# A change to a kernel

A Trainium2 kernel in raw Bass. Each change is traced through the code before it is run; then its result is given, and at the end why.

## The inputs

From the reference program:

~~~python
D_MODEL = 2048
BATCH = 1
SEQ = 256
DEPTH = 1
HEAD_DIM = 128
N_ATTN_HEADS = 8
ATTN_WIDTH = N_ATTN_HEADS * HEAD_DIM
N_CONV_GROUPS = 8
CONV_CH = N_CONV_GROUPS * HEAD_DIM
MIX_WIDTH = ATTN_WIDTH + CONV_CH
IN_COLS = 3 * ATTN_WIDTH + 2 * CONV_CH
CONV_K = 31
MOBA_BLOCK = 256
MOBA_TOPK = 3
Q_CHUNK = 128
D_FF = -(-8 * D_MODEL // (3 * 256)) * 256
N_MOD = 6
RMS_EPS = 1e-6
LN_EPS = 1e-5
NEG_INF = -1e30
CTX_LEN = 256
GRID_W = 64
N_MIXERS = 3
MIXER_NA = 0
MIXER_GMLP = 1
MIXER_CONV = 2
NA_HEADS = 16
HEAD_DIM_2 = D_MODEL // NA_HEADS
WIN_H = 8
WIN_W = 16
QROWS = 2
GM_WIDTH = 2 * D_MODEL
GM_GROUPS = 16
GM_GROUP_DIM = GM_WIDTH // GM_GROUPS
GM_CHUNK = 128
FFN_DIM = 5504
EPS = 1e-6
_drawn_inputs = setup_inputs
def setup_inputs(seed=0):
    out = dict(first_inputs(seed))
    for name, value in second_inputs(seed + 1).items():
        if name != "x":
            out[name + "_2"] = value
    return out
def setup_inputs(seed=0):
    import zlib
    import numpy as np
    out = dict(_drawn_inputs(seed))
    spreads = {}
    factors = {'mix_pre_g': 8.0,
     'mix_post_g': 8.0,
     'conv_b': 5.942,
     'conv_ln_g': 8.0,
     'conv_ln_b': 8.0,
     'ffn_pre_g': 7.252,
     'ffn_post_g': 8.0,
     'norm_mix_g_2': 8.0,
     'b_ada_2': 3.362,
     'na_q_g_2': 8.0,
     'na_k_g_2': 8.0,
     'na_rpb_2': 8.0,
     'ffn_conv_b_2': 42.974,
     'norm_ffn_g_2': 8.0}
    for name, (base, spread) in spreads.items():
        noise = np.random.default_rng([zlib.crc32(name.encode()), seed]).standard_normal(out[name].shape)
        drawn = base * np.exp(spread * noise) if base else spread * noise
        out[name] = __import__('jax').numpy.asarray(drawn.astype(out[name].dtype))
    for name, factor in factors.items():
        out[name] = (out[name] * factor).astype(out[name].dtype)
    return out
~~~

## The kernel

This version passes the check below. Parts that the changes do not touch are left out, as marked.

~~~python
from contextlib import ExitStack
import concourse.bass as bass
from concourse import mybir
F32 = mybir.dt.float32
F32R = mybir.dt.float32r
ALU = mybir.AluOpType
ACT = mybir.ActivationFunctionType
AX = mybir.AxisListType.X
P = 128
D = 2048
KD = D // P
SEQ = 256
NT = SEQ // P
HD = 128
C = 512
GH = C // HD
TILE = 1024
RING = 4
CT = KD * C // TILE
H1 = 8
TAPS = 31
FF1 = 5632
# ... lines 23 to 38 left out
T_FF1 = T_OUT1 + 2 * KD
T_DOWN1 = T_FF1 + 2 * NCH * CT
T_QKV2 = T_DOWN1 + 2 * (FF1 // P)
T_OUT2 = T_QKV2 + 12 * CT
T_FF2 = T_OUT2 + 2 * KD
T_DOWN2 = T_FF2 + 2 * NCH * CT
T_END = T_DOWN2 + 2 * (FF2 // P)
UNITS = 2 * KD
def program(nc, ins, out):
    ctx = ExitStack()
    with ctx:
# ... lines 50 to 61 left out
        h_hi, h_lo = h_both[:, 0, :, :], h_both[:, 1, :, :]
# ... lines 63 to 67 left out
        acc0 = at("acc0", [P, D], 112 * KB)
        acc1 = at("acc1", [P, D], 120 * KB)
        ff = at("ff", [P, 48, SEQ], 128 * KB)
        hc_hi = at("hc_hi", [P, KD, SEQ], 144 * KB, F32R)
        hc_lo = at("hc_lo", [P, KD, SEQ], 160 * KB, F32R)
# ... lines 73 to 89 left out
        diag = at("diag", [P, 4, P], E + 24 * KB)
        ctx_n = [at("ctx_n0", [P, D], E + 8 * KB), at("ctx_n1", [P, D], E - 4 * KB)]
# ... lines 92 to 107 left out
        junk_h = at("junk_h", [P, TILE], E + 4 * KB)
        out_bufs = (at("gy_o", [P, NT, TILE], 144 * KB), at("scr_o", [P, NT, TILE], 168 * KB))
        down_bufs = (at("gy_d", [P, NT, TILE], 32 * KB), at("scr_d", [P, NT, TILE], 48 * KB))
        h_f = at("h_f", [P, 2, C], E + 20 * KB)
# ... lines 112 to 122 left out
        ident = at("ident", [P, P], S0)
        ones = at("ones", [P, P], S0 + 512)
# ... lines 125 to 129 left out
        cols = at("cols", [P, 10, KD], S0 + 4064)
        stat = at("stat", [P, 64], S0 + 4704)
# ... lines 132 to 136 left out
        ps = ctx.enter_context(nc.psum_tensor("ps", [P, 8, C], F32))
        table_d = nc.dram_tensor("rpb_table", (H2 * DR, GRID, LANES), F32, kind="Internal").ap()
        skew_d = nc.dram_tensor("rpb_skewed", (GRID, H2 * DR, GRID), F32, kind="Internal").ap()
        TABLE_PARTS = 8
        TABLE_ROWS = H2 * DR // TABLE_PARTS
        TABLE_DMAS = H2 + 2 * TABLE_PARTS + 1
        def sem(name):
            return ctx.enter_context(nc.semaphore(name))
# ... lines 145 to 147 left out
        tile_used = sem("tile_used")
# ... lines 149 to 158 left out
        ada_used = sem("ada_used")
# ... lines 160 to 171 left out
        tr_done = [sem(f"tr_done{i}") for i in range(2)]
        tr_free = [sem(f"tr_free{i}") for i in range(2)]
# ... lines 174 to 176 left out
        xn_ready = sem("xn_ready")
        hhi_ready = sem("hhi_ready")
        hlo_ready = sem("hlo_ready")
        sig_ready = sem("sig_ready")
        conv_step = sem("conv_step")
# ... lines 182 to 187 stand in the diff
        sq_ready = sem("sq_ready")
        sq_read = sem("sq_read")
        later_done = sem("later_done")
        half_read = sem("half_read")
        half_squares = sem("half_squares")
        x_half = sem("x_half")
# ... lines 194 to 209 left out
        x_ready = sem("x_ready")
        dve_step = sem("dve_step")
        act_step = sem("act_step")
# ... lines 213 to 219 stand in the diff
            m += n
        USE0 = {"a0": 0, "k1": 1, "gate1": 3, "qkv2": 3 + NCH, "gate2": 11 + NCH}
        USE1 = {"g": 0, "v1": 2, "up1": 4, "kc2": 4 + NCH, "up2": 8 + NCH}
        USE2 = {"a1": 0, "q1": 1, "ff1": 3, "qkv2": 3 + NCH}
        F_OUT1, F_DOWN1 = 0, KD
        F_OUT2 = F_DOWN1 + 2 * (FF1 // P)
        F_DOWN2 = F_OUT2 + KD
        ORDER1 = [*range(GH), *range(H1, KD), *range(GH, H1)]
        ORDER2 = list(range(KD))
# ... lines 229 to 234 stand in the diff
        PER_GROUP = 2 * GH
        CONV_ROUNDS = [(tap, 0, 4) for tap in range(TAPS)] + [(tap, 4, 6) for tap in range(TAPS)]
# ... lines 237 to 440 left out
            def link(ins_):
                steps[0] += 1
                ins_.then_inc(pool_step, 1)
                pool.wait_ge(pool_step, steps[0])
# ... lines 445 to 543 left out
        def _(act):
            steps = [0]
            def link(ins_):
                steps[0] += 1
                ins_.then_inc(act_step, 1)
                act.wait_ge(act_step, steps[0])
            def hi(T, j):
                s = j % RING
                act.wait_ge(raw_landed[s], T * (16 // RING) + 16 * (j // RING + 1))
                act.wait_ge(tile_used, T + j + 1)
                act.activation(w_hi[:, s, :], raw[:, s, :], ACT.Copy).then_inc(hi_ready, 1)
# ... lines 555 to 563 left out
            act.wait_ge(tr_done[0], 1)
            act.activation(cact[:, :], ps[:, 6, 0:48], ACT.Silu).then_inc(cact_ready, 1)
            act.activation(vecs[:, :], ps[:, 6, 0:112], ACT.Copy).then_inc(tr_free[0], 2)
            link(act.activation(stat[:, 63:64], ones[:, 0:1], ACT.Copy))
            def row_squares(ss, src, n, hold=None):
                if hold is not None:
                    act.wait_ge(*hold)
                act.activation(junk[:, :], src, ACT.Square, accum_out=stat[:, 32 + n % 4:33 + n % 4]).then_inc(ss_ready, 1)
# ... lines 572 to 595 stand in the diff
                row_squares(t, x[:, NT - 1 - t, :], t)
            act.wait_ge(tr_done[1], 1)
            act.activation(cvec[:, :], ps[:, 7, 0:24 + H1 * TAPS], ACT.Copy).then_inc(tr_free[1], 1)
            act.wait_ge(tr_done[1], 2)
            act.activation(fcw[:, :, :], ps[:, 7, 0:344].rearrange("p (t r) -> p t r", t=4), ACT.Copy).then_inc(tr_free[1], 1)
# ... lines 601 to 703 left out
            def half_stats(norm, phase, ts=(1, 0)):
                if norm is None:
                    return
                for t in ts:
                    if norm:
                        y = ps[:, 4 * t:4 * t + 2, :].rearrange("p b n -> p (b n)")
                        link(act.activation(junk_h[:, :], y, ACT.Square, accum_out=stat[:, 44 + t:45 + t]))
                        act.activation(stat[:, 46 + t:47 + t], stat[:, 44 + t:45 + t], ACT.Identity,
# ... lines 712 to 720 stand in the diff
                act.wait_ge(x_half, 2 * phase + 2 - t)
                link(act.activation(junk_h[:, :], x[:, t, 0:TILE], ACT.Square, accum_out=stat[:, 50 + t:51 + t]))
                link(act.activation(stat[:, 52 + t:53 + t], stat[:, 50 + t:51 + t], ACT.Identity,
                                    scale=1.0 / D, bias=eps_rms[:, :]))
            def x_stat(n, phase, t):
                act.wait_ge(x_ready, 2 * phase + 2 - t)
# ... lines 727 to 748 stand in the diff
                    stage_hi(o_first(m)[0], order[m])
            def out_rest(T0, order, norm, phase):
                act.activation(stat[:, 61:62], ones[:, 0:1], ACT.Sqrt)
# ... lines 752 to 759 left out
            for i in range(2):
# ... lines 761 to 801 left out
                for g in range(H1):
                    act.wait_ge(ln_ready, g // 2 + 1)
                    act.activation(ff[:, 8 + g, :], ff[:, 8 + g, :], ACT.Silu,
                                   scale=cvec[:, H1 + g:H1 + g + 1], bias=cvec[:, 2 * H1 + g:2 * H1 + g + 1])\
                        .then_inc(silu_done, 1)
                act.wait_ge(silu_done, H1)
                attention(PER_GROUP, M["att1"], NT, lambda h: slice(GH + h, GH + h + 1),
# ... lines 809 to 816 stand in the diff
                def one(m, k):
                    hi(T0, m)
# ... lines 819 to 863 left out
            for t in range(NT):
                act.dma_start(ctx_n[t][:, :], ins["ctx_2"][0, t * P:(t + 1) * P, :]).then_inc(ctx_landed, 16)
            def ctx_stats(o):
                if o == 4:
# ... lines 868 to 879 stand in the diff
                SQ = i * 3 + 1
                def squares(b, n):
                    act.wait_ge(sq_read, SQ + n)
                    act.activation(p_t[:, :, :], ps[:, 2 * b:2 * b + 2, :], ACT.Square).then_inc(sq_ready, 1)
                    act.wait_ge(head_ss, i * 3 + (n + 1))
                    act.activation(stat[:, 16:24], stat[:, 8:16], ACT.Sqrt, scale=1.0 / HD,
                                   bias=eps_rms[:, :]).then_inc(head_std, 1)
# ... lines 887 to 927 left out
            attention(3 * PER_GROUP + UNITS1, M["att2"], 2 * NT, lambda h: slice(3 * GH + h, 3 * GH + h + 1),
# ... lines 929 to 935 stand in the diff
                act.activation(z_of[pair][:, 0:groups, :], ps[:, 4 * pair:4 * pair + groups, SEQ:2 * SEQ], ACT.Copy)\
                    .then_inc(zlo_ready, 1)
            def middle_tap(pair, col, groups):
                for g in range(groups):
                    act.activation(conv_t[:, g, :], z_of[pair][:, g, :], ACT.Identity,
                                   scale=fcw[:, 1, bass.ds(col + g, 1)],
                                   bias=fcw[:, 3, bass.ds(col + g, 1)]).then_inc(cv_ready, 1)
# ... lines 943 to 981 left out
        def _(dve):
            steps = [0]
            def link(ins_, off=0):
                steps[0] += 1
                ins_.then_inc(dve_step, 1)
                dve.wait_ge(dve_step, off + steps[0])
            def lo(T, j):
                s = j % RING
                dve.wait_ge(hi_ready, T + (j + 1))
                dve.tensor_tensor(w_lo[:, s, :], raw[:, s, :], w_hi[:, s, :].bitcast(F32), ALU.subtract).then_inc(lo_ready, 1)
            def unit(n, k, half, vec, acc, then_ctx=None):
# ... lines 993 to 995 left out
                ins_ = dve.scalar_tensor_tensor(out=a, in0=ada[:, half, :], scalar=cact[:, bass.ds(k + vec * KD, 1)],
                                                in1=a, op0=ALU.mult, op1=ALU.add)
                if then_ctx is not None:
                    a2 = then_ctx[:, half * TILE:(half + 1) * TILE]
                    ins_ = dve.scalar_tensor_tensor(out=a2, in0=ada[:, half, :], scalar=cact[:, bass.ds(k + 2 * KD, 1)],
# ... lines 1001 to 1008 left out
            def clear(acc):
                dve.memset(acc[:, :], 0.0).then_inc(acc_clear, 1)
# ... lines 1011 to 1020 left out
            def gate_rows(M_, post=None):
                for c in range(4):
                    b = c % 2
                    dve.wait_ge(tr_done[b], M_ + c // 2 + 1)
                    dst = acc0[:, c * C:(c + 1) * C]
                    if post is not None:
                        ins_ = dve.tensor_tensor(dst, ps[:, 6 + b, :], post[:, c * C:(c + 1) * C], ALU.mult)
                    else:
                        ins_ = dve.tensor_copy(dst, ps[:, 6 + b, :])
                    ins_.then_inc(tr_free[b], 1)
            def rows_rstd(n):
                dve.wait_ge(std_ready, n + 1)
                r = stat[:, 40 + n % 4:41 + n % 4]
                link(dve.reciprocal(r, stat[:, 36 + n % 4:37 + n % 4]))
                return r
# ... lines 1036 to 1059 stand in the diff
            for n in range(8):
                e, t = n // 2, 1 - n % 2
# ... lines 1062 to 1065 left out
            def shift_of(q):
                b, m_ = sums_bank(q)
                idx, k = (1, 3)[q >= 8], sums_of(q)[1] * 4
# ... lines 1069 to 1230 left out
                def beside(u):
                    mixer_lo(T + 3 * CT + u + 3)
                    conv_sums(conv_rounds(u))
                    conv_taps()
# ... lines 1235 to 1237 left out
            def half_gated(norm, phase, bufs, ts=(1, 0)):
                gy = bufs[0]
                for t in ts:
                    if norm:
                        dve.wait_ge(half_squares, 2 * phase + 2 - t)
                    y = ps[:, 4 * t:4 * t + 2, :].rearrange("p b n -> p (b n)")
                    dve.tensor_tensor(gy[:, t, :], y, acc0[:, 0:TILE], ALU.mult).then_inc(half_read, 1)
                if not norm:
                    for t in ts:
# ... lines 1247 to 1281 stand in the diff
                    out_tile(T0, F0, order, m)
                    if m == KD + RING + 1:
                        half_gated(norm, phase, out_bufs)
                    units(m)
# ... lines 1286 to 1296 left out
            for g in range(0, H1, 2):
                dve.tensor_tensor(cv[:, g:g + 2, :], cv[:, g:g + 2, :], rstd_ln[:, :].unsqueeze(1).to_broadcast([P, 2, SEQ]),
                                  ALU.mult).then_inc(ln_ready, 1)
            def beside_out1(u):
                out_tile(T_OUT1, F_OUT1, ORDER1, BESIDE + 1 + u)
                if u in SC2_ATT:
                    scale_unit(SC2_LN + 2 + SC2_ATT.index(u))
            def later_sc2(m):
                if m in SC2_OUT:
                    scale_unit(SC2_LN + 2 + len(SC2_ATT) + m - SC2_OUT[0])
# ... lines 1307 to 1314 stand in the diff
                    for n in range(CT):
                        lo(T, n + 3)
                        units(i, n)
# ... lines 1318 to 1405 left out
            def d_g1_middle(m):
                if m in G1_MIDDLE:
                    u = G1_MIDDLE.index(m)
                    unit(UNITS * 8 + 8 + u, (8 + u) // 2, u % 2, 1, acc1)
            def d_bias(i, j):
                if j == 3:
# ... lines 1412 to 1431 stand in the diff
            QKV2_LINKS = 3 + 3 * PER_GROUP
            def qkv2(i, looped, shift=0, sec=0, following=True):
                T = T_QKV2 + i * (3 * CT)
                Mb = i * 7 + (M["qkv2"] + shift)
# ... lines 1436 to 1482 left out
            out_tile(T_OUT2, F_OUT2, ORDER2, BESIDE)
            softmax(3 * PER_GROUP + UNITS1, M["att2"], 2 * NT, bias_t, 3 * (32 * GH),
# ... lines 1485 to 1492 stand in the diff
            def z_sum(pair, i, groups=GH):
                dve.wait_ge(zlo_ready, 2 * i + (pair + 1))
                z = z_of[pair][:, 0:groups, :]
                dve.tensor_tensor(z, ps[:, 4 * pair:4 * pair + groups, 0:SEQ], z, ALU.add).then_inc(pair_free[pair], 1)
# ... lines 1497 to 1563 left out
                dve.wait_ge(ff_ready, 2 * NCH + 1)
            K = FF2 // P
# ... lines 1566 to 1572 stand in the diff
            pe.sem_inc(tile_used, RING)
            pe.sem_inc(ada_used, 2 + 4 * UNITS)
            pe.sem_inc(ut_done, 1)
            for s in pair_free:
                pe.sem_inc(s, 1)
# ... lines 1578 to 1594 stand in the diff
                            pe.matmul(o, hi_[:, k, a], wl, start=False, stop=False)
                            mm = pe.matmul(o, lo_[:, k, a], wh, start=False, stop=(k == KD - 1))
# ... lines 1597 to 1611 stand in the diff
                if j == 0:
                    pe.wait_ge(pair_free[pair], use + 1)
                for kk in range(2):
                    k = 2 * j + kk
                    for g in range(width // P):
# ... lines 1617 to 1620 left out
                        mm = pe.matmul(o, w_lo[:, s, a], h_hi[:, k, :], start=False,
                                       stop=(k == KD - 1 and (g % 2 == 1 or g == width // P - 1)))
                mm.then_inc(tile_used, 1)
            def wide_tile(T, j0, j, part, use, width=C):
                s = (j0 + j) % RING
                pe.wait_ge(lo_ready, T + (j0 + j + 1 + RING))
                if j == 0:
                    pe.wait_ge(pair_free[part], use + 1)
                for kk in range(2):
                    k = 2 * j + kk
                    for g in range(width // P):
                        a = slice(kk * width + g * P, kk * width + (g + 1) * P)
                        pe.matmul(ps[:, 4 * part + g, :].rearrange("p (a n) -> p a n", a=2), w_hi[:, s, a],
                                  h_both[:, :, k, :], start=(k == 0), stop=False)
                        mm = pe.matmul(ps[:, 4 * part + g, 0:SEQ], w_lo[:, s, a], h_hi[:, k, :], start=False,
                                       stop=(k == KD - 1))
                mm.then_inc(tile_used, 1)
# ... lines 1638 to 1650 left out
            def sum_columns(acc, m_, bank=6):
                for b in range(2):
                    bank_free(b, m_)
                    for k in range(8):
                        kk = 8 * b + k
                        mm = pe.matmul(ps[:, bank + b, k:k + 1], acc[:, kk * P:(kk + 1) * P], ones[:, 0:1],
                                       start=True, stop=True)
                    mm.then_inc(tr_done[b], 1)
            def sum_rows(m_, acc=acc0):
                for c in range(4):
                    b = c % 2
# ... lines 1662 to 1688 stand in the diff
            pe.wait_ge(vec_landed, 16 * 7)
            pe.transpose(ps[:, 6, 0:112], st_vec[:, :], ident[0:112, 0:112]).then_inc(tr_done[0], 2)
            def group(g):
                q, kg_ = g // 4, g % 4
                slot = slot_of(g)
                b, m_ = sums_bank(q)
                if kg_ == 0:
                    pe.wait_ge(tr_free[b], m_)
# ... lines 1697 to 1885 left out
            for g in range(H1):
                mm = pe.matmul(ps[:, 7, 0:SEQ], mean1[:, :], sq_ln[:, g * SEQ:(g + 1) * SEQ], start=(g == 0), stop=(g == H1 - 1))
            mm.then_inc(tr_done[1], 1)
            out_first(T_OUT1, F_OUT1, None, range(1, 2))
            attention(PER_GROUP, M["att1"], NT, qkv_written, lambda u: out_tile(T_OUT1, F_OUT1, BESIDE + u), tight=True)
            def second_scale():
                pe.wait_ge(half_read, 2)
                pe.wait_ge(half_squares, 2)
# ... lines 1894 to 1900 stand in the diff
                    for t in range(NT):
                        mm = pe.transpose(ps[:, bank + g // 2, (g % 2 * NT + t) * P:(g % 2 * NT + t + 1) * P],
                                          u_tok[:, t, g * P:(g + 1) * P], ident[:, :])
                mm.then_inc(ut_done, 1)
            def gate_up_1(start_, end):
                with pe.Fori(start_, end) as i:
                    T = T_FF1 + CT + i * (2 * CT)
                    def middle():
# ... lines 1909 to 1953 left out
            def first_scale():
                pe.wait_ge(ada_used, 2 + 8 * UNITS)
                pe.wait_ge(pair_free[2], USE2["ff1"] + NCH + 1)
# ... lines 1957 to 1959 left out
            K = FF1 // P
            down_phase(T_DOWN1, F_DOWN1, K, M["lat"], ((0, USE0["gate1"] + NCH), (2, USE2["ff1"] + NCH - 1)),
                       (1, USE1["up1"] + NCH),
# ... lines 1963 to 1975 stand in the diff
                def q_columns():
                    pe.wait_ge(pair_free[2], i * 2 + (USE2["qkv2"] + 2))
                    to_columns(nat_a, Mb)
                def k_columns():
                    pe.wait_ge(pair_free[0], i * 2 + (USE0["qkv2"] + 2))
# ... lines 1981 to 1983 left out
                def v_written():
# ... lines 1985 to 1991 stand in the diff
                              lambda u: chunk_tile(T, 3 * CT, u, [(*lat, 2, i * 2 + (USE2["qkv2"] + 2))]))
            with pe.Fori(0, 2) as i:
                qkv2(i)
            pe.wait_ge(ada_used, 2 + 10 * UNITS)
            sum_columns(acc1, M["b_sh2"])
            qkv2(2, 1)
            qkv2(3, 1, False)
            out_first(T_OUT2, F_OUT2, ((0, USE0["qkv2"] + 8), (2, USE2["qkv2"] + 8)), range(2))
            attention(3 * PER_GROUP + UNITS1, M["att2"], 2 * NT, none, lambda u: out_tile(T_OUT2, F_OUT2, BESIDE + u), tight=True)
# ... lines 2001 to 2007 stand in the diff
                sum_rows(M["b_g2"])
            for start_, end in ((0, 4), (4, 5), (5, NCH - 2)):
                with pe.Fori(start_, end) as i:
                    T = T_FF2 + CT + i * (2 * CT)
                    if start_ == 5:
                        for b in range(2):
                            pe.wait_ge(tr_free[b], M["end"])
# ... lines 2015 to 2028 left out
def kernel(**inputs):
# ... lines 2030 to 2034 left out
    for name in _INS:
        a = np.ascontiguousarray(inputs[name])
        arrays[f"in_{name}"] = a
        ins[name] = nc.dram_tensor(f"in_{name}", a.shape, mybir.dt.from_np(a.dtype), kind="ExternalInput").ap()
# ... lines 2039 to 2042 left out
~~~

## The check

Each version is built for the chip and then run in the instruction-level simulator with its race detector on. The run must end, and the outputs must be finite and agree with the reference within bounds. A version can fail by a data race, a semaphore race, a deadlock, NaN or inf, wrong values, a read of memory that it has not written, or a refusal by the build. The simulator fills memory that was never written with NaN and refuses most reads of bytes that still belong to an earlier tile. The race detector takes semaphore waits and drains, with what follows from them, as order. Queue order serves between TensorE's matmuls and transposes, except in the row-tile case below; on another engine it does not order a compute instruction's write after an earlier compute instruction's read, whatever the distance. It also counts as data races, when nothing orders them, two engines on one PSUM bank and 32-partition quadrant, reads included; two matmuls from different row tiles of one tiling mode into one bank and quadrant; and two Pool instructions in which different Q7 cores both read or both write the same 16 partitions, the cores being counted from each operand's start partition. A wait on an engine's compute instruction covers its earlier compute instructions. Most reads of SBUF or PSUM bytes last written under another tensor's name are refused, padding included.

## Change 1, to the kernel above

~~~diff
--- before.py
+++ after.py
@@ -182,6 +182,11 @@
         conv_prod = sem("conv_prod")
         conv_add = sem("conv_add")
         std_ready = sem("std_ready")
+        y_read = sem("y_read")
+        g1_sums = sem("g1_sums")
+        g1_read = sem("g1_read")
+        ctx_std = sem("ctx_std")
+        ctx_scaled = sem("ctx_scaled")
         head_ss = sem("head_ss")
         head_std = sem("head_std")
         dev_ready = sem("dev_ready")
@@ -213,7 +218,7 @@
         M, m = {}, 0
         for name, n in (("vec", 2), ("start", 8), ("a_g1", 4), ("a_sh2", 2), ("att1a", 4), ("a_sh2b", 2),
                         ("ln", 1), ("att1", 4), ("a_sc2", 1), ("x2", 4), ("a_g2", 2),
-                        ("b_sh1", 2), ("b_sc1", 2), ("lat", 4), ("ctx", 4), ("b_g1", 2),
+                        ("b_sh1", 2), ("b_sc1", 2), ("lat", 4), ("ctx", 4),
                         ("qkv2", 14), ("b_sh2", 1), ("qkv2b", 10), ("att2", 4), ("b_sc2", 1), ("x7", 4),
                         ("b_g2", 2), ("end", 0)):
             M[name] = m
@@ -229,6 +234,8 @@
         BESIDE = 3
         G1_MIDDLE = (44, 45, 46, 47, 50, 52, 54, 56, 57, 58)
         PH_OUT1, PH_DOWN1, PH_OUT2, PH_DOWN2 = range(4)
+        ROWS_TURN = ((1, 0), (1, 1), (0, 0), (0, 1), (1, 2), (0, 2), (1, 3), (0, 3))
+        ROWS_PLAIN = tuple((1 - o, e) for e in range(4) for o in range(NT))
         def down_parts(K):
             return K // 4, -(-K // 4) + 4
         UNITS1 = 16
@@ -572,24 +579,32 @@
                 act.wait_ge(ss_ready, ss + 1)
                 act.activation(stat[:, 36 + n % 4:37 + n % 4], stat[:, 32 + n % 4:33 + n % 4], ACT.Sqrt,
                                scale=1.0 / D, bias=eps_rms[:, :]).then_inc(std_ready, 1)
-            def modulated(n0, m_, e, idx):
-                for o in range(NT):
-                    t = NT - 1 - o
-                    n = n0 + 2 * e + o
-                    act.wait_ge(tr_done[t], m_ + e + 1)
-                    if n >= 2:
-                        act.wait_ge(hlo_ready, n - 1)
-                    for k in range(4):
-                        kk = 4 * e + k
-                        s = act.activation(h_f[:, o, k * P:(k + 1) * P], ps[:, 6 + t, k * P:(k + 1) * P], ACT.Identity,
-                                           scale=cols[:, idx, kk:kk + 1], bias=cols[:, idx + 1, kk:kk + 1])
-                    s.then_inc(tr_free[t], 1)
-            def first_chunk(T, n0, m_, idx, extra=lambda n: None):
-                modulated(n0, m_, 0, idx)
+            def modulated(n0, m_, s_, order, idx):
+                e, b, n = order[s_][1], 1 - s_ % 2, n0 + s_
+                act.wait_ge(tr_done[b], m_ + s_ // 2 + 1)
+                if n >= 2:
+                    act.wait_ge(hlo_ready, n - 1)
+                for k in range(4):
+                    kk = 4 * e + k
+                    s = act.activation(h_f[:, s_ % 2, k * P:(k + 1) * P], ps[:, 6 + b, k * P:(k + 1) * P], ACT.Identity,
+                                       scale=cols[:, idx, kk:kk + 1], bias=cols[:, idx + 1, kk:kk + 1])
+                s.then_inc(tr_free[b], 1)
+            def ctx_modulated(e):
+                for b in range(2):
+                    act.wait_ge(tr_done[b], M["ctx"] + e + 1)
+                    act.wait_ge(hlo_ready, 24 + 2 * e + b - 1)
+                    for k in range(2):
+                        kk = 4 * e + 2 * b + k
+                        s = act.activation(h_f[:, b, k * SEQ:(k + 1) * SEQ], ps[:, 6 + b, k * SEQ:(k + 1) * SEQ], ACT.Identity,
+                                           scale=cols[:, 6, kk:kk + 1], bias=cols[:, 7, kk:kk + 1])
+                    s.then_inc(tr_free[b], 1)
+            def first_chunk(T, n0, m_, idx):
+                for s_ in (0, 1):
+                    modulated(n0, m_, s_, ROWS_PLAIN, idx)
                 for n in range(CT):
                     if n < 3:
-                        modulated(n0, m_, n + 1, idx)
-                    extra(n)
+                        for s_ in (2 * n + 2, 2 * n + 3):
+                            modulated(n0, m_, s_, ROWS_PLAIN, idx)
                     hi(T, n + 3)
             act.wait_ge(x_landed, 16)
             for t in range(NT):
@@ -712,9 +727,10 @@
                                        scale=1.0 / D, bias=eps_rms[:, :]).then_inc(half_squares, 1)
                     else:
                         x_first(phase, t)
-            def y_stat(n, t):
+            def y_stat(n, t, phase):
                 y = ps[:, 4 * t + 2:4 * t + 4, :].rearrange("p b n -> p (b n)")
-                link(act.activation(junk_h[:, :], y, ACT.Square, accum_out=stat[:, 48 + t:49 + t]))
+                act.activation(junk_h[:, :], y, ACT.Square, accum_out=stat[:, 48 + t:49 + t]).then_inc(y_read, 1)
+                act.wait_ge(y_read, 2 * phase + 2 - t)
                 act.activation(stat[:, 36 + n % 4:37 + n % 4], stat[:, 48 + t:49 + t], ACT.Sqrt,
                                scale=1.0 / D, bias=stat[:, 46 + t:47 + t]).then_inc(std_ready, 1)
             def x_first(phase, t):
@@ -727,22 +743,37 @@
                 link(act.activation(junk_h[:, :], x[:, t, TILE:D], ACT.Square, accum_out=stat[:, 54 + t:55 + t]))
                 act.activation(stat[:, 36 + n % 4:37 + n % 4], stat[:, 54 + t:55 + t], ACT.Sqrt,
                                scale=1.0 / D, bias=stat[:, 52 + t:53 + t]).then_inc(std_ready, 1)
-            def boundary(n, phase, Tend, norm):
-                if norm:
-                    act.wait_ge(later_done, phase + 1)
-                    act.wait_ge(half_squares, 2 * phase + 2)
-                    y_stat(n, 1)
-                    x_first(phase, 1)
-                    act.wait_ge(tile_used, Tend + RING)
-                    y_stat(n + 1, 0)
-                    n += 2
+            def boundary(n, phase, Tend):
                 x_stat(n, phase, 1)
                 hi(Tend, 0)
-                if norm:
-                    x_first(phase, 0)
                 hi(Tend, 1)
                 x_stat(n + 1, phase, 0)
                 hi(Tend, 2)
+            def turn(n, phase, Tend, n0, m_, idx, beside=lambda n: None):
+                def rows(s_):
+                    modulated(n0, m_, s_, ROWS_TURN, idx)
+                act.wait_ge(later_done, phase + 1)
+                act.wait_ge(half_squares, 2 * phase + 2)
+                y_stat(n, 1, phase)
+                hi(Tend, 0)
+                x_first(phase, 1)
+                x_stat(n + 1, phase, 1)
+                act.wait_ge(tile_used, Tend + RING)
+                y_stat(n + 2, 0, phase)
+                hi(Tend, 1)
+                rows(0)
+                x_first(phase, 0)
+                rows(1)
+                hi(Tend, 2)
+                x_stat(n + 3, phase, 0)
+                hi(Tend, 3)
+                rows(2)
+                for j in range(5):
+                    rows(3 + j)
+                    hi(Tend, 4 + j)
+                for j in range(9, CT + 3):
+                    beside(j - 9)
+                    hi(Tend, j)
             def out_tile(T0, order, m):
                 hi(T0, m)
                 if m < KD:
@@ -809,8 +840,7 @@
                           lambda u: out_tile(T_OUT1, ORDER1, BESIDE + 1 + u), tight=True)
             act.wait_ge(o_used, UNITS1)
             out_rest(T_OUT1, ORDER1, True, PH_OUT1)
-            boundary(2, PH_OUT1, T_FF1, True)
-            first_chunk(T_FF1, 8, M["x2"], 2)
+            turn(2, PH_OUT1, T_FF1, 8, M["x2"], 2)
             FIRST_ROWS = (2, 3, 4)
             def down_phase(T0, F0, K, norm, phase, after_first, late=lambda o: None):
                 a, b = down_parts(K)
@@ -868,12 +898,17 @@
                     row_squares(2, ctx_n[1][:, :], 6, (ctx_landed, 16 * NT))
                 if o == 6:
                     row_squares(3, ctx_n[0][:, :], 7)
+                if o in (9, 11):
+                    t = int(o == 9)
+                    act.wait_ge(ctx_std, 2 - t)
+                    act.activation(ctx_n[t][:, :], ctx_n[t][:, :], ACT.Copy, scale=stat[:, 43 - t:44 - t]).then_inc(ctx_scaled, 1)
             def last_u():
                 columns_of_u(NCH - 1, 6)
                 act.wait_ge(pair_free[2], USE2["ff1"] + NCH + 1)
             down_phase(T_DOWN1, F_DOWN1, FF1 // P, True, PH_DOWN1, last_u, ctx_stats)
-            boundary(8, PH_DOWN1, T_QKV2, True)
-            first_chunk(T_QKV2, 16, M["lat"], 4, lambda n: modulated(24, M["ctx"], n - 4, 6) if n >= 4 else None)
+            turn(8, PH_DOWN1, T_QKV2, 16, M["lat"], 4, ctx_modulated)
+            for e in range(2, 4):
+                ctx_modulated(e)
             def qkv2(i, shift=0, following=True):
                 T = T_QKV2 + i * (3 * CT)
                 Mb = i * 7 + (M["qkv2"] + shift)
@@ -929,7 +964,7 @@
                       lambda u: out_tile(T_OUT2, ORDER2, BESIDE + 1 + u), tight=True)
             act.wait_ge(o_used, UNITS1 + 32)
             out_rest(T_OUT2, ORDER2, False, PH_OUT2)
-            boundary(12, PH_OUT2, T_FF2, False)
+            boundary(12, PH_OUT2, T_FF2)
             first_chunk(T_FF2, 32, M["x7"], 8)
             def z_low(pair, T, groups):
                 chunk_wait(T, (pair + 1) * CT)
@@ -1036,24 +1071,28 @@
             def make_diag(n, slot):
                 r = rows_rstd(n)
                 dve.tensor_scalar(diag[:, slot, :], ident[:, :], r, None, ALU.mult).then_inc(xn_ready, 1)
-            def split(n0, m_, e, hi_, lo_):
-                for o in range(NT):
-                    t = NT - 1 - o
-                    n = n0 + 2 * e + o
-                    f = h_f[:, o, :].rearrange("p (k n) -> p k n", k=4)
-                    at_ = (slice(None), slice(4 * e, 4 * e + 4), slice(t * P, (t + 1) * P))
-                    dve.wait_ge(tr_free[t], m_ + e + 1)
-                    dve.tensor_copy(hi_[at_], f).then_inc(hhi_ready, 1)
-                    dve.wait_ge(hhi_ready, n + 1)
-                    dve.tensor_tensor(lo_[at_], f, hi_[at_].bitcast(F32), ALU.subtract).then_inc(hlo_ready, 1)
-            def first_chunk(T, n0, m_, units, extra=lambda n: None):
-                split(n0, m_, 0, h_hi, h_lo)
+            def split(n, b, m_, at_, f, hi_, lo_):
+                dve.wait_ge(tr_free[b], m_)
+                dve.tensor_copy(hi_[at_], f).then_inc(hhi_ready, 1)
+                dve.wait_ge(hhi_ready, n + 1)
+                dve.tensor_tensor(lo_[at_], f, hi_[at_].bitcast(F32), ALU.subtract).then_inc(hlo_ready, 1)
+            def split_rows(n0, m_, s_, order):
+                t, e = order[s_]
+                split(n0 + s_, 1 - s_ % 2, m_ + s_ // 2 + 1, (slice(None), slice(4 * e, 4 * e + 4), slice(t * P, (t + 1) * P)),
+                      h_f[:, s_ % 2, :].rearrange("p (k n) -> p k n", k=4), h_hi, h_lo)
+            def split_ctx(e):
+                for b in range(2):
+                    k = 4 * e + 2 * b
+                    split(24 + 2 * e + b, b, M["ctx"] + e + 1, (slice(None), slice(k, k + 2), slice(0, SEQ)),
+                          h_f[:, b, :].rearrange("p (k n) -> p k n", k=2), hc_hi, hc_lo)
+            def first_chunk(T, n0, m_):
+                for s_ in (0, 1):
+                    split_rows(n0, m_, s_, ROWS_PLAIN)
                 for n in range(CT):
                     if n < 3:
-                        split(n0, m_, n + 1, h_hi, h_lo)
-                    extra(n)
+                        for s_ in (2 * n + 2, 2 * n + 3):
+                            split_rows(n0, m_, s_, ROWS_PLAIN)
                     lo(T, n + 3)
-                    units(n)
             dve.wait_ge(const_ready, 2)
             make_diag(0, 1)
             make_diag(1, 0)
@@ -1247,35 +1286,63 @@
                         dve.wait_ge(half_read, 2 * phase + 2 - t)
                         xt = x[:, t, 0:TILE]
                         dve.tensor_tensor(xt, xt, gy[:, t, :], ALU.add).then_inc(x_half, 1)
-            def update(t, phase, bufs, norm, n=0):
-                gy, scr = bufs
+            def gated(t, scr):
                 y = ps[:, 4 * t + 2:4 * t + 4, :].rearrange("p b n -> p (b n)")
-                if norm:
-                    r = rows_rstd(n)
-                    dve.wait_ge(half_read, 2 * phase + 2)
-                    xt = x[:, t, 0:TILE]
-                    dve.scalar_tensor_tensor(out=xt, in0=gy[:, t, :], scalar=r, in1=xt, op0=ALU.mult, op1=ALU.add)\
-                        .then_inc(x_half, 1)
-                    link(dve.scalar_tensor_tensor(out=scr[:, t, :], in0=y, scalar=r, in1=acc0[:, TILE:D],
-                                                  op0=ALU.mult, op1=ALU.mult))
-                else:
-                    link(dve.tensor_tensor(scr[:, t, :], y, acc0[:, TILE:D], ALU.mult))
+                return dve.tensor_tensor(scr[:, t, :], y, acc0[:, TILE:D], ALU.mult)
+            def update(t, phase, bufs):
+                scr = bufs[1]
+                link(gated(t, scr))
                 xt = x[:, t, TILE:D]
                 dve.tensor_tensor(xt, xt, scr[:, t, :], ALU.add).then_inc(x_ready, 1)
-            def boundary(n, phase, Tend, bufs, norm):
+            def boundary(n, phase, Tend, bufs):
                 dve.wait_ge(later_done, phase + 1)
-                update(1, phase, bufs, norm, n)
+                update(1, phase, bufs)
                 dve.wait_ge(tile_used, Tend + RING)
-                update(0, phase, bufs, norm, n + 1)
+                update(0, phase, bufs)
                 if phase == PH_DOWN2:
                     return
-                if norm:
-                    n += 2
                 make_diag(n, 1)
                 lo(Tend, 0)
                 make_diag(n + 1, 0)
                 lo(Tend, 1)
                 lo(Tend, 2)
+            def turn(n, phase, Tend, bufs, n0, m_, after=lambda: None, beside=lambda n: None):
+                gy, scr = bufs
+                def part(t, half, r):
+                    xt = x[:, t, half * TILE:(half + 1) * TILE]
+                    dve.scalar_tensor_tensor(out=xt, in0=(gy, scr)[half][:, t, :], scalar=r, in1=xt, op0=ALU.mult, op1=ALU.add)\
+                        .then_inc((x_half, x_ready)[half], 1)
+                def rows(s_):
+                    split_rows(n0, m_, s_, ROWS_TURN)
+                dve.wait_ge(later_done, phase + 1)
+                dve.wait_ge(half_read, 2 * phase + 2)
+                dve.wait_ge(y_read, 2 * phase + 1)
+                gated(1, scr)
+                r = rows_rstd(n)
+                part(1, 0, r)
+                part(1, 1, r)
+                lo(Tend, 0)
+                dve.wait_ge(tile_used, Tend + RING)
+                dve.wait_ge(y_read, 2 * phase + 2)
+                gated(0, scr)
+                make_diag(n + 1, 1)
+                r = rows_rstd(n + 2)
+                part(0, 0, r)
+                lo(Tend, 1)
+                rows(0)
+                part(0, 1, r)
+                rows(1)
+                lo(Tend, 2)
+                make_diag(n + 3, 0)
+                lo(Tend, 3)
+                rows(2)
+                for j in range(5):
+                    rows(3 + j)
+                    lo(Tend, 4 + j)
+                after()
+                for j in range(9, CT + 3):
+                    beside(j - 9)
+                    lo(Tend, j)
             def out_rest(T0, F0, order, norm, phase, units=lambda m: None):
                 units(BESIDE + PER_GROUP)
                 for m in range(BESIDE + 1 + PER_GROUP, 2 * KD):
@@ -1307,8 +1374,7 @@
             softmax(PER_GROUP, M["att1"], NT, causal, None, beside_out1, tight=True)
             out_rest(T_OUT1, F_OUT1, ORDER1, True, PH_OUT1, later_sc2)
             scale_cols(M["a_sc2"], 2, 64, 4)
-            boundary(2, PH_OUT1, T_FF1, out_bufs, True)
-            first_chunk(T_FF1, 8, M["x2"], lambda n: None)
+            turn(2, PH_OUT1, T_FF1, out_bufs, 8, M["x2"])
             def gate_up_1(start, end, units):
                 with dve.Fori(start, end) as i:
                     T = T_FF1 + CT + i * (2 * CT)
@@ -1412,20 +1478,22 @@
                     dve.wait_ge(acc_bias[1], 48)
             def d_ctx(m):
                 d_g1_middle(m)
-                if m == FF1 // P + RING + 7:
-                    make_diag(6, 3)
-                    make_diag(7, 2)
+                if m in (FF1 // P + RING + 6, FF1 // P + RING + 8):
+                    n = 6 + int(m == FF1 // P + RING + 8)
+                    dve.wait_ge(std_ready, n + 1)
+                    dve.reciprocal(stat[:, 36 + n:37 + n], stat[:, 32 + n:33 + n]).then_inc(ctx_std, 1)
             a, b = down_parts(FF1 // P)
             down_phase(T_DOWN1, F_DOWN1, FF1 // P,
                        [(1, 5, d_sc1), (5, 6, d_sc1_cols), (6, 7, d_bias), (7, a, d_g1(0, 7)),
                         (b, 2 * (FF1 // P) // RING, d_g1(8 + len(G1_MIDDLE), b))], True, PH_DOWN1, d_ctx)
-            boundary(8, PH_DOWN1, T_QKV2, down_bufs, True)
-            def ctx_rows(n):
-                if n >= 4:
-                    split(24, M["ctx"], n - 4, hc_hi, hc_lo)
-            first_chunk(T_QKV2, 16, M["lat"], lambda n: None, ctx_rows)
-            gate_rows(M["b_g1"])
-            clear(acc1)
+            def b_g1_rows():
+                for c in range(4):
+                    dve.wait_ge(g1_sums, c + 1)
+                    dve.tensor_copy(acc0[:, c * C:(c + 1) * C], ps[:, c, :]).then_inc(g1_read, 1)
+                clear(acc1)
+            turn(8, PH_DOWN1, T_QKV2, down_bufs, 16, M["lat"], b_g1_rows, split_ctx)
+            for e in range(2, 4):
+                split_ctx(e)
             dve.wait_ge(acc_bias[1], 64)
             dve.wait_ge(norm_landed, 32)
             dve.tensor_copy(stat[:, 62:63], stat[:, 63:64]).then_inc(sq_read, 1)
@@ -1485,8 +1553,8 @@
                     lambda u: out_tile(T_OUT2, F_OUT2, ORDER2, BESIDE + 1 + u), tight=True)
             scale_cols(M["b_sc2"], 8, 96)
             out_rest(T_OUT2, F_OUT2, ORDER2, False, PH_OUT2)
-            boundary(12, PH_OUT2, T_FF2, out_bufs, False)
-            first_chunk(T_FF2, 32, M["x7"], lambda n: None)
+            boundary(12, PH_OUT2, T_FF2, out_bufs)
+            first_chunk(T_FF2, 32, M["x7"])
             clear(acc0)
             dve.wait_ge(acc_bias[0], 32)
             dve.tensor_copy(stat[:, 62:63], stat[:, 63:64]).then_inc(ff_ready, 1)
@@ -1566,7 +1634,7 @@
             a, b = down_parts(K)
             down_phase(T_DOWN2, F_DOWN2, K, [(1, a, lambda i, j: None), (b, 2 * K // RING, lambda i, j: None)],
                        False, PH_DOWN2, after_first=last_taps)
-            boundary(14, PH_DOWN2, T_END, down_bufs, False)
+            boundary(14, PH_DOWN2, T_END, down_bufs)
         @block.tensor
         def _(pe):
             pe.sem_inc(lo_ready, RING)
@@ -1578,17 +1646,19 @@
             def bank_free(b, m_):
                 if not (isinstance(m_, int) and m_ == 0):
                     pe.wait_ge(tr_free[b], m_)
-            def chunk_tile(T, j0, j, targets, width=C, early=False):
+            def chunk_tile(T, j0, j, targets, width=C, early=False, ts=range(NT), ready=None):
                 s = (j0 + j) % RING
                 pe.wait_ge(lo_ready, T + (j0 + j + 1 + RING))
                 for (hi_, lo_, pair, use) in targets:
                     if j == 0:
                         pe.wait_ge(pair_free[pair], use + 1)
+                    if ready is not None and hi_ is hc_hi:
+                        pe.wait_ge(hlo_ready, ready)
                     for kk in range(2):
                         k = 2 * j + kk
                         wh = w_hi[:, s, kk * width:(kk + 1) * width]
                         wl = w_lo[:, s, kk * width:(kk + 1) * width]
-                        for t in range(NT):
+                        for t in ts:
                             o = ps[:, 2 * pair + t, 0:width]
                             a = slice(t * P, (t + 1) * P)
                             pe.matmul(o, hi_[:, k, a], wh, start=(k == 0), stop=False)
@@ -1597,15 +1667,16 @@
                     if early:
                         mm.then_inc(early_done, 1)
                         early = False
-                mm.then_inc(tile_used, 1)
-            def chunk(T, j0, targets, width=C, middle=None, last=None):
+                if 0 in ts:
+                    mm.then_inc(tile_used, 1)
+            def chunk(T, j0, targets, width=C, middle=None, last=None, rows_ready=None):
                 for j in range(CT):
                     if j == 4 and middle is not None:
                         middle()
                     if j == CT - 1 and last is not None:
                         chunk_tile(T, j0, j, last, width, True)
                     else:
-                        chunk_tile(T, j0, j, targets, width)
+                        chunk_tile(T, j0, j, targets, width, ready=None if rows_ready is None else rows_ready + j // 2 * 2 + 2)
             def columns_tile(T, j0, j, pair, use, width=C):
                 s = (j0 + j) % RING
                 pe.wait_ge(lo_ready, T + (j0 + j + 1 + RING))
@@ -1662,27 +1733,48 @@
                     bank_free(b, m_ + c // 2)
                     pe.matmul(ps[:, 6 + b, :], ones[:, :], acc[:, c * C:(c + 1) * C], start=True, stop=True)\
                         .then_inc(tr_done[b], 1)
-            def scaled_rows(src, slot, m_, e, xn):
-                for o in range(NT):
-                    t = NT - 1 - o
-                    pe.wait_ge(xn_ready, xn + o + 1)
-                    bank_free(t, m_ + e)
-                    for k in range(4):
-                        kk = 4 * e + k
-                        mm = pe.matmul(ps[:, 6 + t, k * P:(k + 1) * P], src(t)[:, kk * P:(kk + 1) * P],
-                                       diag[:, slot + t, :], start=True, stop=True)
-                    mm.then_inc(tr_done[t], 1)
-            def first_chunk(T, tile, m_, xn, n0, extra=lambda j: None):
-                rows = lambda e: scaled_rows(lambda t: x[:, t, :], 0, m_, e, xn)
-                rows(0)
-                rows(1)
+            def rows(m_, s_, order, xn):
+                (t, e), b = order[s_], 1 - s_ % 2
+                pe.wait_ge(xn_ready, xn + 2 - t)
+                bank_free(b, m_ + s_ // 2)
+                for k in range(4):
+                    kk = 4 * e + k
+                    mm = pe.matmul(ps[:, 6 + b, k * P:(k + 1) * P], x[:, t, kk * P:(kk + 1) * P], diag[:, t, :],
+                                   start=True, stop=True)
+                mm.then_inc(tr_done[b], 1)
+            def first_chunk(T, tile, m_, xn, n0):
+                for s_ in range(4):
+                    rows(m_, s_, ROWS_PLAIN, xn)
                 for j in range(CT):
                     if j == 1 or j == 3:
-                        rows(2 + j // 2)
-                    extra(j)
+                        for s_ in (3 + j, 4 + j):
+                            rows(m_, s_, ROWS_PLAIN, xn)
                     if j % 2 == 0:
                         pe.wait_ge(hlo_ready, n0 + j + 2)
                     tile(T, 0, j)
+            def turn(T, target, m_, xn, n0, between=lambda: None, beside=lambda j: None):
+                def tile(j, ts):
+                    if len(ts) < NT:
+                        pe.wait_ge(hlo_ready, n0 + ROWS_TURN.index((ts[0], j // 2)) + 1)
+                    else:
+                        pe.wait_ge(hlo_ready, n0 + j // 2 * 2 + 2)
+                    chunk_tile(T, 0, j, [target], ts=ts)
+                def more(s_):
+                    rows(m_, s_, ROWS_TURN, xn)
+                more(0)
+                more(1)
+                for j in range(3):
+                    tile(j, (1,))
+                more(2)
+                tile(3, (1,))
+                more(3)
+                between()
+                for j in range(RING):
+                    tile(j, (0,))
+                    more(4 + j)
+                for j in range(RING, CT):
+                    tile(j, range(NT))
+                    beside(j - RING)
             lat = (h_hi, h_lo)
             con = (hc_hi, hc_lo)
             pe.wait_ge(const_ready, 2)
@@ -1894,7 +1986,7 @@
                 pe.wait_ge(ada_used, 2 + 5 * UNITS)
                 sum_columns(acc_s, M["a_sc2"], 4)
             out_rest(T_OUT1, F_OUT1, M["a_sc2"], second_scale)
-            first_chunk(T_FF1, lambda *a: chunk_tile(*a, [(*lat, 0, USE0["gate1"])]), M["x2"], 2, 8)
+            turn(T_FF1, (*lat, 0, USE0["gate1"]), M["x2"], 2, 8)
             def columns_of_u(i, bank):
                 pe.wait_ge(pair_free[1], i + (USE1["up1"] + 2))
                 for g in range(GH):
@@ -1963,13 +2055,21 @@
                        [(1, 5, first_scale), (5, (K - 1) // RING, none), (-(-(K + 1) // RING), (2 * K - RING) // RING, none)],
                        last_u)
             def ctx_rows(e):
-                scaled_rows(lambda t: ctx_n[t], 2, M["ctx"], e, 4)
-            first_chunk(T_QKV2, lambda *a: chunk_tile(*a, [(*lat, 2, USE2["qkv2"])]), M["lat"], 6, 16,
-                        lambda j: ctx_rows(j - 5) if j >= 5 else None)
-            ctx_rows(3)
-            pe.wait_ge(hlo_ready, 32)
-            pe.wait_ge(ada_used, 2 + 9 * UNITS)
-            sum_rows(M["b_g1"], acc1)
+                pe.wait_ge(ctx_scaled, NT)
+                for b in range(2):
+                    bank_free(b, M["ctx"] + e)
+                    for k in range(2):
+                        kk = 4 * e + 2 * b + k
+                        for t in range(NT):
+                            mm = pe.transpose(ps[:, 6 + b, (k * NT + t) * P:(k * NT + t + 1) * P],
+                                              ctx_n[t][:, kk * P:(kk + 1) * P], ident[:, :])
+                    mm.then_inc(tr_done[b], 1)
+            def b_g1_sums():
+                pe.wait_ge(ada_used, 2 + 9 * UNITS)
+                for c in range(4):
+                    pe.matmul(ps[:, c, :], ones[:, :], acc1[:, c * C:(c + 1) * C], start=True, stop=True).then_inc(g1_sums, 1)
+            turn(T_QKV2, (*lat, 2, USE2["qkv2"]), M["lat"], 4, 16, b_g1_sums, ctx_rows)
+            pe.wait_ge(g1_read, 4)
             def qkv2(i, shift=0, following=True):
                 T = T_QKV2 + i * (3 * CT)
                 Mb = i * 7 + (M["qkv2"] + shift)
@@ -1985,7 +2085,7 @@
                     pe.wait_ge(pair_free[0], i * 2 + (USE0["qkv2"] + 3))
                 both_k = [(*lat, 0, i * 2 + USE0["qkv2"]), (*con, 1, i + USE1["kc2"])]
                 both_v = [(*lat, 2, i * 2 + (USE2["qkv2"] + 1)), (*con, 0, i * 2 + (USE0["qkv2"] + 1))]
-                chunk(T, CT, both_k, middle=q_columns, last=both_k)
+                chunk(T, CT, both_k, middle=q_columns, last=both_k, rows_ready=24)
                 chunk(T, 2 * CT, both_v, middle=k_columns, last=both_v[::-1])
                 if following:
                     attention(i * PER_GROUP + UNITS1, Mb + 3, 2 * NT, v_written,
@@ -2001,7 +2101,7 @@
             pe.wait_ge(ada_used, 2 + 11 * UNITS)
             sum_columns(acc1, M["b_sc2"])
             out_rest(T_OUT2, F_OUT2, M["x7"])
-            first_chunk(T_FF2, lambda *a: wide_tile(*a, 0, USE0["gate2"]), M["x7"], 8, 32)
+            first_chunk(T_FF2, lambda *a: wide_tile(*a, 0, USE0["gate2"]), M["x7"], 6, 32)
             def second_gate(i):
                 pe.wait_ge(ada_used, 2 + 12 * UNITS)
                 pe.wait_ge(pair_free[1], i + (USE1["up2"] + 2))
~~~

### Trace

1. Hunks in order.
 - New semaphores `y_read`, `g1_sums`, `g1_read`, `ctx_std`, `ctx_scaled`; `b_g1` leaves the M table; `ROWS_TURN` and `ROWS_PLAIN` appear.
 - ACT: `modulated` handles one slot; new `ctx_modulated`; `y_stat` counts `y_read`; `turn` replaces the normed `boundary` plus `first_chunk`; `ctx_stats` scales ctx_n in place.
 - DVE: `split_rows`, `split_ctx`, `gated`, `turn`; reciprocals for ctx; `b_g1_rows` from banks 0-3.
 - PE: `chunk_tile` gains `ts` and `ready`; `rows`, `turn`, `ctx_rows` by transpose, `b_g1_sums`; the xn base becomes 4, then 6.

2. `y_read`. ACT increments it once per `y_stat`: 1, 2 in phase 0 and 3, 4 in phase 1. ACT waits 2*phase+2-t, giving 1, 2 and 3, 4. DVE waits 2*phase+1 before `gated(1)` and 2*phase+2 before `gated(0)`. Could both engines read banks 6,7 or 2,3 together? The Trainium skill's PSUM page counts even read against read as a collision, but each DVE read follows the counted ACT read. The removed `link` is also replaced: `y_read` counts the Square itself, so the following Sqrt sees its accumulator.

3. `gated(1, scr)` is unlinked and `part(1,1,r)` reads scr. `rows_rstd(n)` between them waits on a linked reciprocal, which covers earlier DVE instructions. For t=0, `make_diag(n+1,1)` and `rows_rstd(n+2)` do the same.

4. Standard deviation indices. ACT posts n (y,1), n+1 (x,1), n+2 (y,0), n+3 (x,0); DVE consumes them in that order. For n=8 the columns are 36, 37, 38, 39, all distinct. `x_first(phase,1)` waits x_half 2*phase+1, then `x_stat` waits x_ready 2*phase+1; DVE posts both through part(1,0) and part(1,1) before `lo(Tend,0)`. No cycle arises: `y_stat(n,1)` and `hi(Tend,0)` precede those waits on ACT.

5. First trips on PE. `more(0)`: t=1, e=0, bank 7, waits xn_ready xn+1, posted by `make_diag(n+1,1)` after both gated reads, so banks 7, 6, 2 and 3 are no longer read. `more(1)`: bank 6. Tiles 0-2 with ts=(1,) wait hlo n0+1, n0+1, n0+2. `more(2)` waits xn+2, from `make_diag(n+3,0)`, and tr_free[1] m+1, from ACT rows(0). Tile 3 needs lo 3, which DVE issues after that diag and before rows(2). `more(3)` needs tr_free[0] m+1, from rows(1). It proceeds.

6. Does the ring deadlock because ts=(1,) does not release tiles? `hi(Tend,4)` needs tile_used T+5, that is tile 0's second pass. That pass needs hlo n0+3, from rows(2), issued before hi 4 on ACT and before lo 4 on DVE. Middle: ACT j=2 runs rows(5), needing `more(5)` after tile 1, then hi 6, needing tile 2, which waits n0+4 from rows(3). Last: rows(7) needs `more(7)` after tile 3; hi 8 needs tile 4, which waits n0+6. Tile 6 waits n0+8, supplied. Every edge points backwards.

7. h_f reuse: `modulated` waits hlo_ready n-1, the completion of n-2, which used the same slot s%2. For ctx n=24 the wait is 23, which closes slot 0 against n=22; n=25 waits 24.

8. Partial accumulation: ts selects bank 2*pair+t. Each bank gets its own start at k=0 and k runs on in order over the tiles. Slots 0-3 stay valid for the second pass because tile_used is withheld until it.

9. `b_g1_sums` writes banks 0-3 while QKV2's target pair 2 uses 4,5. It follows `more(0)`'s xn wait, which covers gated(0) on banks 2,3 and, through `y_read`, ACT's reads. First-half readers precede the `half_read` and `half_squares` waits. PE then waits `g1_read` 4 before later use of pairs 0 and 1. The DVE copy into acc0 follows gated's reads through links. `clear(acc1)` follows g1_sums 4. Each PE matmul is one 512-column bank, so operands are legal.

10. ctx scaling. n=6: DVE reads column 38 and writes 42; n=7: 39 to 43. ACT t=1 waits ctx_std 1 and uses 42; t=0 waits 2 and uses 43. Its in-place write follows its own squares through std_ready and ctx_std. PE waits ctx_scaled 2 before transposing fp32 ctx_n, all 16 column groups. Whether o=9 and o=11 on ACT come late enough against DVE's m=54 and 56 depends on the left-out down-phase loop, so that stays open.

11. Context counts. `split_ctx(e)`, b writes k=4e+2b and the next at n=24+2e+b. Tile j reads k=2j, 2j+1 and waits 24+j//2*2+2, at least 24+j+1. The `last` call at j=7 passes no `ready`; j=6 already waited 32. PE ctx_rows(0..3) follow tiles 4-7; ACT takes e=0,1 beside hi 9,10 and e=2,3 after. hi 9 needs tile 5 and hi 10 needs tile 6; ctx_rows wait only on `ctx_scaled` and on earlier modulated banks. It closes.

12. Bytes. In `turn`, rows(0) writes h_hi and h_lo before `part(0,1,r)` reads scr[:,0,:]; formerly both updates finished first. For OUT1 the buffers lie at 144 and 168 KB. For DOWN1, gy_d is 32-40 KB and scr_d 48-56 KB. The address of h_both is left out. Were the part of h_lo that rows(0) writes over 48-52 KB, scr would be overwritten before the read. A gy overlap with h_lo alone would be ordered, since split waits hhi_ready n+1 after part(0,0). The printed lines do not settle the placement.

13. x: `more(0)` and `more(1)` read x[:,1] after part(1,0/1); part(0,·) writes x[:,0] only, and PE reads it after xn+2. Diag slots 1 and 0 were last read by PE work ordered earlier. Removal of the ctx diags leaves xn at 4 for lat and 6 for x7, matching two per turn.

14. The counts, banks and ring close. Riskiest is the early h write beside the live scr half in DOWN1, resting on an unseen address; the riskiest printed access is `b_g1_sums` into banks 0-3, closed by xn_ready and `g1_read`. No printed line gives a fault, so the forecast is a pass with reserve.

Verdict before the run: it passes the check (chance of passing: 60 in 100).

### Result

The version passed the check.

## Why change 1 passed

A near version failed with a data race:

~~~text
PsumBankConflict: PSUM bank conflict (core 0): DVE READ(ps) and the earlier Activation READ(ps) both use PSUM bank 6, partitions 0-31, and nothing orders them: the earlier instruction is Activation instruction #444 and engine DVE is only synchronized with Activation instructions through #443.
Prior Instruction I-3784 : ACT Activation wait:S[half_squares]>=2 out=[dt.float32@junk_h_101_set:[[1024, 128], [1, 1024]], dt.float32@stat_128_set+49:[[64, 128], [1, 1]]] in=[dt.float32@ps_set+3072:[[4096, 128], [1, 1024]], 0, 1, 0] func=ActivationFunctionType.Square  update:S[act_step]++1
[cut]
~~~

From that version to this one:

~~~diff
--- before.py
+++ after.py
@@ -183,4 +183,5 @@
         conv_add = sem("conv_add")
         std_ready = sem("std_ready")
+        y_read = sem("y_read")
         g1_sums = sem("g1_sums")
         g1_read = sem("g1_read")
@@ -727,7 +728,8 @@
                     else:
                         x_first(phase, t)
-            def y_stat(n, t):
+            def y_stat(n, t, phase):
                 y = ps[:, 4 * t + 2:4 * t + 4, :].rearrange("p b n -> p (b n)")
-                link(act.activation(junk_h[:, :], y, ACT.Square, accum_out=stat[:, 48 + t:49 + t]))
+                act.activation(junk_h[:, :], y, ACT.Square, accum_out=stat[:, 48 + t:49 + t]).then_inc(y_read, 1)
+                act.wait_ge(y_read, 2 * phase + 2 - t)
                 act.activation(stat[:, 36 + n % 4:37 + n % 4], stat[:, 48 + t:49 + t], ACT.Sqrt,
                                scale=1.0 / D, bias=stat[:, 46 + t:47 + t]).then_inc(std_ready, 1)
@@ -753,10 +755,10 @@
                 act.wait_ge(later_done, phase + 1)
                 act.wait_ge(half_squares, 2 * phase + 2)
-                y_stat(n, 1)
+                y_stat(n, 1, phase)
                 hi(Tend, 0)
                 x_first(phase, 1)
                 x_stat(n + 1, phase, 1)
                 act.wait_ge(tile_used, Tend + RING)
-                y_stat(n + 2, 0)
+                y_stat(n + 2, 0, phase)
                 hi(Tend, 1)
                 rows(0)
@@ -1315,4 +1317,5 @@
                 dve.wait_ge(later_done, phase + 1)
                 dve.wait_ge(half_read, 2 * phase + 2)
+                dve.wait_ge(y_read, 2 * phase + 1)
                 gated(1, scr)
                 r = rows_rstd(n)
@@ -1321,4 +1324,5 @@
                 lo(Tend, 0)
                 dve.wait_ge(tile_used, Tend + RING)
+                dve.wait_ge(y_read, 2 * phase + 2)
                 gated(0, scr)
                 make_diag(n + 1, 1)
~~~

The easiest place to break is the second half of y in `turn`. `gated(1, scr)` reads banks 6 and 7 on DVE, while ACT's Square in `y_stat(n, 1, phase)` reads the same banks. The old `update` ran `rows_rstd(n)` first, so its `std_ready` wait already placed DVE after ACT's Square. The change moves the gate product ahead of that wait.

What replaces it is `.then_inc(y_read, 1)` on the Square itself, with `dve.wait_ge(y_read, 2 * phase + 1)` before `gated(1, scr)` and `2 * phase + 2` before `gated(0, scr)`. That gives 1 and 2 in the first turn, 3 and 4 in the second.

The near version lacked these waits. Its Square only raised `act_step`, through `link`. The message names Activation #444, reading ps+3072 (3072/512 = bank 6), accumulating into stat+49, hence t=1, with DVE synchronized only through #443. The DVE instruction is cut, but in DVE's `turn` only `gated(1, scr)` reads bank 6, and the repair adds the wait directly before it.

The deciding rule is in the message and the check: two engines on one bank and quadrant, reads included, need an order. The Trainium skill's PSUM page agrees, reporting the collision for ScalarE and VectorE reads too.

The ring stays live because PE's second pass on tile 0 waits for no rows later than `rows(2)`, issued before `hi(Tend, 4)` and `lo(Tend, 4)`.

On a chip. No chip run of this version is shown, and a pass in the simulator leaves that open.

The trace in hindsight. Step 2 decided it: it asked whether ACT and DVE could read banks 6,7 or 2,3 together and closed that with the `y_read` counts 1, 2 and 3, 4. The near version's message confirms that this was the real risk. Steps 10 and 12 rested on left-out lines: how late `ctx_stats` runs against m=54 and 56, and where `h_both` lies against `scr_d` at 48 to 56 KB. The pass settles both for the checker, with no race, hang or wrong value from either; it does not show the addresses. Step 14 named the unseen address as the riskiest point and `b_g1_sums` as the riskiest printed access, and left out the ACT and DVE reads of banks 6 and 7, where the near version failed.

To carry over. When a PSUM read on one engine is moved ahead of a wait on another engine's result, check whether that wait also kept their reads of the same bank apart, and whether a count on the other reader itself replaces it.
